# A change to a kernel

A Trainium2 kernel in Tile for eight cores. Each change is traced through the code before it is run; then its result is given, and at the end why.

## The inputs

From the reference program:

~~~python
D_MODEL = 1024
BATCH = 1
SEQ = 1024
DEPTH = 1
GRID_W = 64
CTX_LEN = 256
N_MIXERS = 3
NORM_EPS = 1e-6
MOD_CHUNKS = 6
SHORT_CONV_WIDTH = 4
SHORT_CONV_PAD = (2, 1)
LRU_WIDTH = 1280
LRU_BLOCKS = 10
LRU_BLOCK = LRU_WIDTH // LRU_BLOCKS
RG_C = 8.0
HGRN_HEAD_DIM = 128
HGRN_HEADS = D_MODEL // HGRN_HEAD_DIM
HGRN_CHUNK = 32
SSD_INNER = 2 * D_MODEL
SSD_HEAD_DIM = 64
SSD_HEADS = SSD_INNER // SSD_HEAD_DIM
SSD_GROUPS = 8
SSD_HPG = SSD_HEADS // SSD_GROUPS
SSD_STATE = 128
SSD_BC = SSD_GROUPS * SSD_STATE
SSD_CONV_DIM = SSD_INNER + 2 * SSD_BC
SSD_CHUNK = 64
FFN_HIDDEN = 2816
FFN_CONV = 3
kernel_name = 'hybrid_rglru_hgrn2_ssd_convffn_dit'
~~~

The reference program's inputs, by name, type and shape, before any split over the cores:

~~~text
x: bfloat16 [1, 1024, 1024]
c: bfloat16 [1, 1024]
ctx: bfloat16 [1, 256, 1024]
c_ctx: bfloat16 [1024]
mod_w: bfloat16 [1, 1024, 6144]
mod_b: bfloat16 [1, 6144]
ffn_w_up: bfloat16 [1, 1024, 5632]
ffn_conv_w: bfloat16 [1, 3, 3, 5632]
ffn_conv_b: bfloat16 [1, 5632]
ffn_w_down: bfloat16 [1, 2816, 1024]
lru_w_in: bfloat16 [1, 1024, 2560]
lru_conv_w: bfloat16 [1, 4, 1280]
lru_conv_b: bfloat16 [1, 1280]
lru_gate_w: bfloat16 [1, 2, 2, 10, 128, 128]
lru_gate_b: bfloat16 [1, 2, 2, 10, 128]
lru_lambda: bfloat16 [1, 2, 1280]
lru_w_out: bfloat16 [1, 1280, 1024]
hgrn_lb_logits: bfloat16 [1, 2, 1024]
hgrn_w_in: bfloat16 [0, 1024, 5120]
hgrn_norm_w: bfloat16 [0, 128]
hgrn_w_out: bfloat16 [0, 1024, 1024]
ssd_w_in: bfloat16 [0, 1024, 6208]
ssd_conv_w: bfloat16 [0, 4, 4096]
ssd_conv_b: bfloat16 [0, 4096]
ssd_dt_bias: bfloat16 [0, 2, 32]
ssd_a_log: bfloat16 [0, 2, 32]
ssd_d: bfloat16 [0, 32]
ssd_norm_w: bfloat16 [0, 2048]
ssd_w_out: bfloat16 [0, 2048, 1024]
final_norm_w: bfloat16 [1024]
~~~

## The kernel

This version passes the check below.

~~~python
import numpy as np
import ml_dtypes
from concourse import mybir
import concourse.bass as bass
BF = mybir.dt.bfloat16
F32 = mybir.dt.float32
A = mybir.ActivationFunctionType
O = mybir.AluOpType
G = [list(range(8))]
EPS = 1e-6
def input_shard_spec():
    ax = ("core_a", "core_b", "hbm")
    return {"x": (None, ax, None), "ctx": (None, ax, None)}
def _tables():
    t = np.zeros((128, 192), np.float32)
    t[:, :128] = np.eye(128)
    t[:, 128:160] = np.tile(np.eye(32), (4, 1))
    for dx in range(3):
        for par, rows in enumerate(((3, 0, None, 6), (0, None, 6, 3))):
            for pr, r in enumerate(rows):
                if r is not None:
                    t[r + dx, 160 + 13 * par + 3 * pr + dx] = 1.0
    t[9, 172] = 1.0
    t[9, 185] = 1.0
    return t.astype(ml_dtypes.bfloat16)
def kernel(tc, ins, outs):
    nc = tc.nc
    out = outs[0]
    V, S, P, T, SY = nc.vector, nc.scalar, nc.gpsimd, nc.tensor, nc.sync
    tab = nc.inline_tensor(_tables(), name="tab")
    gb_dram = nc.dram_tensor("gb_dram", [8, 32, 128], BF)
    m2_dram = nc.dram_tensor("m2_dram", [8, 1, 512], BF)
    per = tc.sbuf_pool(name="per", bufs=1)
    pool = per.__enter__()
    bigp = tc.sbuf_pool(name="bigp", bufs=1)
    bp = bigp.__enter__()
    def at(kb, shape, dt, name):
        return bp.tile(shape, dt, name=name, offset=int(kb * 1024))
    ident = pool.tile([128, 192], BF, name="ident")
    eye32 = ident[:, 128:160]
    r1 = pool.tile([16, 128], BF, name="r1")
    rmb = pool.tile([2, 128], BF, name="rmb")
    r2 = pool.tile([18, 128], BF, name="r2")
    mb2 = pool.tile([1, 512], BF, name="mb2")
    gw = pool.tile([128, 4, 128], BF, name="gw")
    gwb = pool.tile([128, 4, 32], BF, name="gwb")
    sel = pool.tile([128, 32], BF, name="sel")
    xown = pool.tile([128, 1024], BF, name="xown")
    frow = pool.tile([10, 704], BF, name="frow")
    mw1 = at(145.5, [128, 8, 256], BF, "mw1")
    mw2 = at(102, [128, 8, 512], BF, "mw2")
    wx = at(128, [128, 8, 256], BF, "wx")
    wy = at(132, [128, 8, 160], BF, "wy")
    wup = at(68, [128, 8, 704], BF, "wup")
    cown = at(157.5, [32, 1024], BF, "cown")
    ms = tc.manual_schedule()
    ms.__enter__()
    SY.dma_start(out=xown[:], in_=ins["x"][0, :, :])
    SY.dma_start(out=cown[:], in_=ins["ctx"][0, :, :])
    S.dma_start(out=r1[0:8, :], in_=ins["c"][0, :].rearrange("(k p) -> k p", p=128))
    S.dma_start(out=r1[8:16, :], in_=ins["c_ctx"][:].rearrange("(k p) -> k p", p=128))
    S.dma_start(out=ident[:], in_=tab[:, :])
    pid = SY.partition_id()
    ppid = P.partition_id()
    hq = pid // 4
    phq = ppid // 4
    warm = pool.tile([128, 1], F32, name="warm")
    V.memset(warm[:], 0.0)
    th = pool.tile([128, 16], F32, name="th")
    S.activation(out=th[:, 0:1], in_=warm[:], func=A.Tanh)
    spid = S.partition_id()
    P.dma_start(out=rmb[:], in_=ins["mod_b"][0, bass.ds(256 * ppid, 256)].rearrange("(k p) -> k p", p=128))
    SY.dma_start(out=mw1[:], in_=ins["mod_w"][0, :, bass.ds(256 * pid, 256)].rearrange("(k p) f -> p k f", p=128))
    wv = ins["lru_w_in"][0]
    S.dma_start(out=wx[:, :, 0:128], in_=wv[:, bass.ds(1280 + 128 * spid, 128)].rearrange("(k p) f -> p k f", p=128))
    SY.dma_start(out=wx[:, :, 128:256], in_=wv[:, bass.ds(2304 + 128 * hq, 128)].rearrange("(k p) f -> p k f", p=128))
    gbv = ins["lru_gate_b"][0].rearrange("d g k c -> (d g) (k c)")
    P.dma_start(out=r2[0:4, :], in_=ins["lru_conv_w"][0, :, bass.ds(128 * ppid, 128)])
    P.dma_start(out=r2[4:5, :], in_=ins["lru_conv_b"][0:1, bass.ds(128 * ppid, 128)])
    P.dma_start(out=r2[5:9, :], in_=gbv[:, bass.ds(128 * ppid, 128)])
    P.dma_start(out=r2[9:11, :], in_=ins["lru_lambda"][0, :, bass.ds(128 * ppid, 128)])
    SY.dma_start(out=r2[11:15, :], in_=ins["lru_conv_w"][0, :, bass.ds(1024 + 128 * hq, 128)])
    SY.dma_start(out=r2[15:16, :], in_=ins["lru_conv_b"][0:1, bass.ds(1024 + 128 * hq, 128)])
    gbv2 = ins["lru_gate_b"][0].rearrange("d g k c -> g d (k c)")
    SY.dma_start(
        out=r2[16:17, :].rearrange("o (g d c) -> o g d c", g=2, d=2),
        in_=gbv2[:, :, bass.ds(1024 + 32 * pid, 32)].unsqueeze(0),
    )
    for g in range(2):
        SY.dma_start(
            out=r2[17:18, 64 * g : 64 * g + 64].rearrange("o (d c) -> o d c", d=2),
            in_=ins["lru_lambda"][0:1, :, bass.ds(1024 + 32 * pid, 32)],
        )
    fv = ins["ffn_conv_w"][0].rearrange("a b (e f) -> (a b) e f", e=2)
    SY.dma_start(out=frow[0:9, :].rearrange("t (e f) -> t e f", e=2), in_=fv[:, :, bass.ds(352 * pid, 352)])
    fb = ins["ffn_conv_b"][0:1, :].rearrange("o (e f) -> o e f", e=2)
    SY.dma_start(out=frow[9:10, :].rearrange("t (e f) -> t e f", e=2), in_=fb[:, :, bass.ds(352 * pid, 352)])
    gwv = ins["lru_gate_w"][0].rearrange("d g k i j -> (d g) k i j")
    def mixer_loads():
        SY.dma_start(out=gw[:], in_=gwv[:, bass.ds(pid, 1), :, :].rearrange("e o i j -> i (e o) j"))
        SY.dma_start(
            out=gwb[:],
            in_=gwv[:, bass.ds(8 + hq, 1), :, bass.ds(32 * (pid % 4), 32)].rearrange("e o i j -> i (e o) j"),
        )
        SY.dma_start(out=sel[:], in_=tab[:, bass.ds(32 * (pid % 4), 32)])
        SY.dma_start(out=wy[:, :, 0:128], in_=wv[:, bass.ds(128 * pid, 128)].rearrange("(k p) f -> p k f", p=128))
        SY.dma_start(out=wy[:, :, 128:160], in_=wv[:, bass.ds(1024 + 32 * pid, 32)].rearrange("(k p) f -> p k f", p=128))
        SY.dma_start(out=mb2[:], in_=ins["mod_b"][0:1, bass.ds(2048 + 512 * pid, 512)])
        SY.dma_start(out=mw2[:], in_=ins["mod_w"][0, :, bass.ds(2048 + 512 * pid, 512)].rearrange("(k p) f -> p k f", p=128))
        for e in range(2):
            SY.dma_start(
                out=wup[:, :, 352 * e : 352 * e + 352],
                in_=ins["ffn_w_up"][0, :, bass.ds(2816 * e + 352 * pid, 352)].rearrange("(k p) f -> p k f", p=128),
            )
        SY.dma_start(out=wout[0][:], in_=ins["lru_w_out"][0, 0:640, :].rearrange("(k p) f -> p k f", p=128))
    wout = [at(92 + 10 * h, [128, 5, 1024], BF, f"wout{h}") for h in range(2)]
    with tc.psum_pool(name="ps1", bufs=1) as pp:
        def bank(name="pb", dt=F32):
            return pp.tile([128, 512], F32, name=name, tag="pb", bufs=8)
        def bankbf():
            return pp.tile([128, 1024], BF, name="pbb", tag="pb", bufs=8)
        def heat(n_, rhs):
            pw_ = bank("heat")
            for _ in range(n_):
                T.matmul(pw_[:], lhsT=ident[:, 0:128], rhs=rhs, start=True, stop=True)
        ss = pool.tile([128, 2], F32, name="ss")
        V.memset(ss[:], 1.0)
        nhalf = pool.tile([128, 2], F32, name="nhalf")
        V.memset(nhalf[:], -0.5)
        quarter = pool.tile([128, 1], F32, name="quarter")
        V.memset(quarter[:], 0.25 * (1.0 + 2.0**-22))
        junk = at(159.5, [128, 1024], BF, "junk")
        junk2 = at(161.5, [32, 1024], BF, "junk2")
        S.activation(out=junk[:], in_=xown[:], func=A.Square, accum_out=ss[:, 0:1])
        c1 = pool.tile([128, 18], F32, name="c1")
        ps = bank()
        T.matmul(ps[:, 0:16], lhsT=r1[:], rhs=ident[0:16, 0:16], start=True, stop=True)
        T.matmul(ps[:, 16:18], lhsT=rmb[:], rhs=ident[0:2, 0:2], start=True, stop=True)
        V.tensor_copy(out=c1[:, 0:16], in_=ps[:, 0:16])
        S.activation(out=th[:], in_=c1[:, 0:16], func=A.Tanh, scale=0.5)
        V.tensor_tensor_reduce(out=junk2[:], in0=cown[:], in1=cown[:], scale=1.0, scalar=0.0, op0=O.mult, op1=O.add, accum_out=ss[0:32, 1:2])
        V.tensor_scalar(out=ss[:], in0=ss[:], scalar1=1.0 / 1024, scalar2=EPS, op0=O.mult, op1=O.add)
        P.tensor_tensor(out=ss[:], in0=ss[:], in1=nhalf[:], op=O.pow)
        V.tensor_scalar(out=th[:], in0=th[:], scalar1=0.5, scalar2=0.5, op0=O.mult, op1=O.add)
        sil = pool.tile([128, 2, 8], BF, name="sil")
        V.tensor_tensor(out=sil[:].rearrange("p v k -> p (v k)"), in0=th[:], in1=c1[:, 0:16], op=O.mult)
        V.tensor_copy(out=c1[:, 16:18], in_=ps[:, 16:18])
        psm = bank()
        for i in range(2):
            for k in range(8):
                T.matmul(psm[:, 2 * i : 2 * i + 2], lhsT=mw1[:, k, 128 * i : 128 * i + 128], rhs=sil[:, :, k], start=(k == 0), stop=(k == 7))
        xs = at(163.5, [128, 1024], BF, "xs")
        cs = at(165.5, [32, 1024], BF, "cs")
        V.tensor_scalar(out=xs[:], in0=xown[:], scalar1=ss[:, 0:1], scalar2=None, op0=O.mult)
        V.tensor_scalar(out=cs[:], in0=cown[:], scalar1=ss[0:32, 1:2], scalar2=None, op0=O.mult)
        md = pool.tile([128, 2, 2], F32, name="md")
        V.tensor_tensor(out=md[:], in0=psm[:, 0:4].rearrange("p (i v) -> p i v", v=2), in1=c1[:, 16:18].unsqueeze(2).to_broadcast([128, 2, 2]), op=O.add)
        xg = [at(167.5 + 1.25 * h, [128, 4, 160], BF, f"xg{h}") for h in range(2)]
        pts = [bankbf() for _ in range(2)]
        for h in range(2):
            for k in range(4):
                kk = 4 * h + k
                T.transpose(pts[h][:, 128 * k : 128 * k + 128], xs[:, 128 * kk : 128 * kk + 128], ident[:, 0:128])
            for k in range(4):
                kk = 4 * h + k
                T.transpose(pts[h][:, 512 + 32 * k : 544 + 32 * k], cs[:, 128 * kk : 128 * kk + 128], ident[0:32, 0:32])
            V.tensor_copy(out=xg[h][:, :, 0:128], in_=pts[h][:, 0:512].rearrange("p (k f) -> p k f", k=4))
            S.activation(out=xg[h][:, :, 128:160], in_=pts[h][:, 512:640].rearrange("p (k f) -> p k f", k=4), func=A.Identity)
        heat(7, xs[:, 0:512])
        mall = pool.tile([128, 8, 4], F32, name="mall")
        xall = [at(48 + 10 * h, [128, 8, 4, 160], BF, f"xall{h}") for h in range(2)]
        with tc.collective(replica_groups=G, shared_outs=[mall[:], xall[0][:], xall[1][:]], sems=3) as cc:
            n = [0, 0, 0]
            n[0] = cc.remote_dma_broadcast_einops(mall[:], md[:].rearrange("p i v -> p (i v)"), remote_sem=cc.sems[0], repeat="R p f -> S p R f")
            for h in range(2):
                n[1 + h] = cc.remote_dma_broadcast_einops(
                    xall[h][:].rearrange("p r k t -> p r (k t)"), xg[h][:].rearrange("p k t -> p (k t)"), remote_sem=cc.sems[1 + h], repeat="R p f -> S p R f"
                )
            cc.wait_inc(cc.sems[0], n[0], acquire=[mall[:]])
            for h in range(2):
                cc.wait_inc(cc.sems[1 + h], n[1 + h], acquire=[xall[h][:]])
        mv = mall[:].rearrange("p r (i v) -> p (r i) v", v=2)
        def xlat(k, r0, nr):
            return xall[k // 4][:, r0 : r0 + nr, k % 4, 0:128]
        def xctx(k):
            return xall[k // 4][:, :, k % 4, 128:160]
        V.tensor_copy(out=gw[0:1, 0, 0:1], in_=xg[1][0:1, 0, 0:1])
        mixer_loads()
        ps = bank()
        c2 = pool.tile([128, 18], F32, name="c2")
        T.matmul(ps[:, 0:18], lhsT=r2[:], rhs=ident[0:18, 0:18], start=True, stop=True)
        V.tensor_copy(out=c2[:], in_=ps[:, 0:18])
        lam = pool.tile([128, 3], F32, name="lam")
        lt = pool.tile([128, 3], F32, name="lt")
        nc4 = pool.tile([128, 3], F32, name="nc4")
        V.tensor_copy(out=lam[:, 0:2], in_=c2[:, 9:11])
        V.tensor_copy(out=lam[:, 2:3], in_=c2[:, 17:18])
        S.activation(out=lt[:], in_=lam[:], func=A.Abs)
        S.activation(out=lt[:], in_=lt[:], func=A.Exp, scale=-1.0)
        S.activation(out=lt[:], in_=lt[:], func=A.Ln, bias=1.0)
        S.activation(out=th[:, 0:1], in_=warm[:], func=A.Tanh)
        gbh = pool.tile([128, 5], F32, name="gbh")
        V.tensor_scalar(out=gbh[:, 0:4], in0=c2[:, 5:9], scalar1=0.5, scalar2=None, op0=O.mult)
        V.tensor_scalar(out=gbh[:, 4:5], in0=c2[:, 16:17], scalar1=0.5, scalar2=None, op0=O.mult)
        V.tensor_scalar(out=lam[:], in0=lam[:], scalar1=-1.0, scalar2=0.0, op0=O.mult, op1=O.max)
        sh = pool.tile([128, 8, 2], BF, name="sh")
        V.tensor_copy(out=sh[:], in_=mv[:, 0:8, :])
        sc1 = pool.tile([128, 8, 2], F32, name="sc1")
        V.tensor_scalar(out=sc1[:], in0=mv[:, 8:16, :], scalar1=1.0, scalar2=None, op0=O.add)
        wl = at(134.75, [128, 8, 416], BF, "wl")
        wc = at(141.5, [128, 8, 256], BF, "wc")
        for k in range(8):
            V.tensor_scalar(out=wl[:, k, 0:256], in0=wx[:, k, :], scalar1=sc1[:, k, 0:1], scalar2=None, op0=O.mult)
            V.tensor_scalar(out=wc[:, k, :], in0=wx[:, k, :], scalar1=sc1[:, k, 1:2], scalar2=None, op0=O.mult)
        cdiag = pool.tile([128, 8, 128], BF, name="cdiag")
        for w in range(2):
            for k in range(4):
                V.tensor_scalar(out=cdiag[:, 4 * w + k, :], in0=ident[:, 0:128], scalar1=c2[:, 11 * w + k : 11 * w + k + 1], scalar2=None, op0=O.mult)
        V.tensor_tensor(out=lt[:], in0=lt[:], in1=lam[:], op=O.add)
        V.tensor_scalar(out=nc4[:], in0=lt[:], scalar1=-4.0, scalar2=None, op0=O.mult)
        psb = bank()
        for w in range(2):
            for k in range(8):
                T.matmul(psb[:, 2 * w : 2 * w + 2], lhsT=wx[:, k, 128 * w : 128 * w + 128], rhs=sh[:, k, :], start=(k == 0), stop=(k == 7))
        bias = pool.tile([128, 8], F32, name="bias")
        V.tensor_copy(out=bias[:, 0:4], in_=psb[:, 0:4])
        PAIRS = [(0, 1), (2, 3), (4, 5), (6, 7), (8, 9), (10, 21), (11, 12), (13, 14), (15, 16), (17, 18), (19, 20)]
        fdg = at(79.25, [128, 11, 3, 4, 32], BF, "fdg")
        def build_fdg(b0, b1):
            for b in range(b0, b1):
                P.tensor_tensor(
                    out=fdg[:, b, :, :, :].rearrange("p x r c -> p r x c"),
                    in0=eye32.unsqueeze(1).unsqueeze(1).to_broadcast([128, 4, 3, 32]),
                    in1=fw[:, b, 0:12].rearrange("p (r x) -> p r x", x=3).unsqueeze(3).to_broadcast([128, 4, 3, 32]),
                    op=O.mult,
                )
        CH = [(0, 512, 2), (512, 512, 514), (1024, 256, 1029)]
        px = [[None] * 3, [None] * 3]
        def xproj(w, h, cis=(0, 1, 2)):
            for ci in cis:
                t0, n, b0 = CH[ci]
                if h == 0:
                    px[w][ci] = bank()
                for k in range(4 * h, 4 * h + 4):
                    if t0 == 1024:
                        lw, rh = wc[:, k, 128 * w : 128 * w + 128], xctx(k)
                    else:
                        lw, rh = wl[:, k, 128 * w : 128 * w + 128], xlat(k, t0 // 128, 4)
                    T.matmul(px[w][ci][:, 0:n], lhsT=lw, rhs=rh, start=(k == 0), stop=(k == 7))
                if h == 1:
                    c = 2 * w + (1 if t0 == 1024 else 0)
                    V.tensor_scalar(out=xbs[w][:, b0 : b0 + n], in0=px[w][ci][:, 0:n], scalar1=bias[:, c : c + 1], scalar2=None, op0=O.add)
        xbs, xc3s = [], []
        for w in range(2):
            xb = at(165.5 + 2.75 * w, [128, 1288], BF, f"xb{w}")
            P.memset(xb[:, 0:2], 0.0)
            P.memset(xb[:, 1026:1029], 0.0)
            P.memset(xb[:, 1285:1288], 0.0)
            xbs.append(xb)
            xc3s.append(at(171 + 3 * w, [128, 1280], BF, f"xc{w}"))
        def conv1(w, ci):
            cb = c2[:, 4:5] if w == 0 else c2[:, 15:16]
            t0, n, b0 = CH[ci]
            pc = bank()
            for k in range(4):
                T.matmul(pc[:, 0:n], lhsT=cdiag[:, 4 * w + k, :], rhs=xbs[w][:, b0 - 2 + k : b0 - 2 + k + n], start=(k == 0), stop=(k == 3))
            o = 0 if t0 == 1024 else 256 + t0
            V.tensor_scalar(out=xc3s[w][:, o : o + n], in0=pc[:, 0:n], scalar1=cb, scalar2=None, op0=O.add)
        trs = [at(32 + 5 * u, [128, 1280], F32, f"tr{u}") for u in range(3)]
        gxs = [at(149.5 + 2.5 * u, [128, 1280], BF, f"gx{u}") for u in range(3)]
        avs = [None, None, None]
        tis = [at(157.5 + 2.5 * u, [128, 1280], BF, f"ti{u}") for u in range(2)] + [at(162.5, [128, 1280], BF, "sq2u")]
        def expo(u):
            np_ = 64 if u == 2 else 128
            avs[u] = at(112 + 5 * u, [128, 1280], F32, f"av{u}")
            S.activation(out=avs[u][0:np_, :], in_=trs[u][0:np_, :], func=A.Exp, scale=nc4[0:np_, u : u + 1], bias=nc4[0:np_, u : u + 1])
            P.tensor_tensor(out=trs[u][0:np_, :], in0=avs[u][0:np_, :], in1=avs[u][0:np_, :], op=O.mult)
        def gateA(u, ci):
            t0, n, b0 = CH[ci]
            src = 0 if t0 == 1024 else 256 + t0
            o = src if u == 0 else t0
            rh = xc3s[0][:, src : src + n]
            pr = bank()
            T.matmul(pr[:, 0:n], lhsT=gw[:, 2 * u, :], rhs=rh, start=True, stop=True)
            S.activation(out=trs[u][:, o : o + n], in_=pr[:, 0:n], func=A.Tanh, scale=0.5, bias=gbh[:, 2 * u : 2 * u + 1])
            pi = bank()
            T.matmul(pi[:, 0:n], lhsT=gw[:, 2 * u + 1, :], rhs=rh, start=True, stop=True)
            S.activation(out=tis[u][:, o : o + n], in_=pi[:, 0:n], func=A.Tanh, scale=0.5, bias=gbh[:, 2 * u + 1 : 2 * u + 2])
        def gxA(u):
            if u == 0:
                V.scalar_tensor_tensor(out=gxs[0][:], in0=tis[0][:], scalar=1.0, in1=xc3s[0][:], op0=O.add, op1=O.mult)
            else:
                V.scalar_tensor_tensor(out=gxs[1][:, 0:1024], in0=tis[1][:, 0:1024], scalar=1.0, in1=xc3s[0][:, 256:1280], op0=O.add, op1=O.mult)
                V.scalar_tensor_tensor(out=gxs[1][:, 1024:1280], in0=tis[1][:, 1024:1280], scalar=1.0, in1=xc3s[0][:, 0:256], op0=O.add, op1=O.mult)
        BCH = [(0, 256, 0, 0), (256, 512, 256, 768), (768, 512, 768, 256)]
        def gateB(ci):
            n0, n, fs, bs = BCH[ci]
            xc = xc3s[1]
            fr, br = xc[:, fs : fs + n], xc[:, bs : bs + n][:, ::-1]
            pr = bank()
            psl = bank()
            for g in range(2):
                for d in range(2):
                    T.matmul(pr[64 * g + 32 * d : 64 * g + 32 * d + 32, 0:n], lhsT=gwb[:, 2 * d + g, :], rhs=(br if d else fr), start=True, stop=True, tile_position=(0, 64 * g + 32 * d))
            for d in range(2):
                T.matmul(psl[64 + 32 * d : 96 + 32 * d, 0:n], lhsT=sel[:], rhs=(br if d else fr), start=True, stop=True, tile_position=(0, 64 + 32 * d))
            S.activation(out=trs[2][:, n0 : n0 + n], in_=pr[:, 0:n], func=A.Tanh, scale=0.5, bias=gbh[:, 4:5])
            V.scalar_tensor_tensor(out=gxs[2][0:64, n0 : n0 + n], in0=trs[2][64:128, n0 : n0 + n], scalar=1.0, in1=psl[64:128, 0:n], op0=O.add, op1=O.mult)
        xproj(0, 0)
        xproj(0, 1, (2, 0, 1))
        for k in range(8):
            P.tensor_scalar(out=wl[:, k, 256:416], in0=wy[:, k, :], scalar1=sc1[:, k, 0:1], scalar2=None, op0=O.mult)
        xproj(1, 0, (2,))
        conv1(0, 2)
        xproj(1, 0, (0,))
        conv1(0, 0)
        gateA(0, 2)
        conv1(0, 1)
        gateA(1, 2)
        gateA(0, 0)
        xproj(1, 0, (1,))
        pcf = bank()
        for P_, bl in enumerate(PAIRS):
            for q in range(2):
                for r in range(2):
                    c0 = 64 * q + 32 * r
                    T.matmul(
                        pcf[c0 : c0 + 32, 13 * P_ : 13 * P_ + 13],
                        lhsT=frow[:, 32 * bl[q] : 32 * bl[q] + 32],
                        rhs=ident[0:10, 160 + 13 * r : 173 + 13 * r],
                        start=True,
                        stop=True,
                        tile_position=(0, c0),
                    )
        fw = pool.tile([128, 11, 13], BF, name="fw")
        V.tensor_copy(out=fw[:].rearrange("p b t -> p (b t)"), in_=pcf[:, 0:143])
        fcb = pool.tile([128, 6, 2], F32, name="fcb")
        b1 = pcf[:, 0:143].rearrange("p (b t) -> p b t", t=13)
        for q in range(2):
            V.tensor_copy(out=fcb[0:64, 0:6, q], in_=b1[64 * q : 64 * q + 64, 0:11:2, 12])
            V.tensor_copy(out=fcb[64:128, 0:5, q], in_=b1[64 * q : 64 * q + 64, 1:10:2, 12])
        V.tensor_copy(out=fcb[64:128, 5, 1:2], in_=b1[64:128, 5, 12:13])
        build_fdg(0, 4)
        gateA(0, 1)
        expo(0)
        gateA(1, 0)
        xproj(1, 1, (2, 0, 1))
        gateA(1, 1)
        expo(1)
        conv1(1, 2)
        conv1(1, 0)
        conv1(1, 1)
        gxA(0)
        for ci in range(3):
            gateB(ci)
        expo(2)
        gxA(1)
        psb2 = bank()
        for k in range(8):
            T.matmul(psb2[:, 0:2], lhsT=wy[:, k, 0:128], rhs=sh[:, k, :], start=(k == 0), stop=(k == 7))
        for k in range(8):
            T.matmul(psb2[0:32, 2:4], lhsT=wy[:, k, 128:160], rhs=sh[:, k, :], start=(k == 0), stop=(k == 7))
        psr = bank()
        for k in range(8):
            T.matmul(psr[0:1, :], lhsT=sil[:, 0, k : k + 1], rhs=mw2[:, k, :], start=(k == 0), stop=(k == 7))
        V.tensor_copy(out=bias[:, 4:6], in_=psb2[:, 0:2])
        for j in range(4):
            V.tensor_copy(out=bias[32 * j : 32 * j + 32, 6:7], in_=psb2[0:32, 2:3])
        md2 = pool.tile([1, 512], BF, name="md2")
        V.tensor_tensor(out=md2[:], in0=psr[0:1, :], in1=mb2[:], op=O.add)
        pyb = bank()
        for k in range(8):
            for j in range(4):
                T.matmul(pyb[32 * j : 32 * j + 32, 0:256], lhsT=wl[:, k, 384:416], rhs=xlat(k, 2 * j, 2), start=(k == 0), stop=(k == 7), tile_position=(0, 32 * j))
        pya = []
        for t0 in (0, 512):
            py = bank()
            for k in range(8):
                T.matmul(py[:], lhsT=wl[:, k, 256:384], rhs=xlat(k, t0 // 128, 4), start=(k == 0), stop=(k == 7))
            pya.append(py)
        with tc.collective(replica_groups=G, shared_outs=[m2_dram[:, :, :]], sems=1) as cc:
            n = cc.remote_dma_broadcast_einops(m2_dram[:, :, :], md2[:], remote_sem=cc.sems[0], repeat="R p f -> S R p f")
            cc.wait_inc(cc.sems[0], n, acquire=[m2_dram[:, :, :]])
        m2 = m2_dram[:, :, :].rearrange("r o f -> (r o f)")
        gbc1 = at(145.5, [128, 1024], BF, "gbc1")
        gbc2 = at(147.5, [128, 256], BF, "gbc2")
        r3 = pool.tile([16, 128], BF, name="r3")
        SY.dma_start(out=wout[1][:], in_=ins["lru_w_out"][0, 640:1280, :].rearrange("(k p) f -> p k f", p=128))
        SY.dma_start(out=gbc1[:], in_=m2[0:1024].unsqueeze(0).to_broadcast([128, 1024]))
        SY.dma_start(out=r3[:], in_=m2[1024:3072].rearrange("(k p) -> k p", p=128))
        fnw = pool.tile([128, 256], BF, name="fnw")
        for c in range(4):
            SY.dma_start(out=gbc2[32 * c : 32 * c + 32, :], in_=m2[3072 + 256 * c : 3328 + 256 * c].unsqueeze(0).to_broadcast([32, 256]))
            SY.dma_start(out=fnw[32 * c : 32 * c + 32, :], in_=ins["final_norm_w"][256 * c : 256 * c + 256].unsqueeze(0).to_broadcast([32, 256]))
        fold = pool.tile([128, 4, 32], F32, name="fold")
        P.tensor_copy(out=fold[:], in_=eye32.unsqueeze(1).to_broadcast([128, 4, 32]))
        epsc = pool.tile([128, 1], F32, name="epsc")
        P.memset(epsc[:], EPS)
        for u in (0, 2, 1):
            np_ = 64 if u == 2 else 128
            S.activation(out=tis[u][0:np_, :], in_=trs[u][0:np_, :], func=A.Sqrt, scale=-0.25, bias=quarter[0:np_, :])
        hs = [at(2.5 * u, [128, 1280], BF, f"hh{u}") for u in range(3)]
        gya = at(165.5, [128, 1024], BF, "gya")
        gyb = at(167.5, [32, 1024], BF, "gyb")
        hb2 = at(169.5, [32, 1024], BF, "hb2")
        gB = at(173.5, [32, 1024], BF, "gB")
        gA = at(171.5, [128, 1024], BF, "gA")
        for j in range(4):
            S.activation(out=gyb[:, 256 * j : 256 * j + 256], in_=pyb[32 * j : 32 * j + 32, 0:256], func=A.Gelu_apprx_tanh, bias=bias[32 * j : 32 * j + 32, 6:7])
        V.tensor_tensor(out=gxs[0][:], in0=gxs[0][:], in1=tis[0][:], op=O.mult)
        V.tensor_tensor_scan(out=hs[0][:], data0=avs[0][:], data1=gxs[0][:], initial=0.0, op0=O.mult, op1=O.add)
        P.tensor_tensor(out=gxs[1][:], in0=gxs[1][:], in1=tis[1][:], op=O.mult)
        V.tensor_tensor(out=gxs[2][0:64, :], in0=gxs[2][0:64, :], in1=tis[2][0:64, :], op=O.mult)
        V.tensor_tensor_scan(out=hs[2][0:64, :], data0=avs[2][0:64, :], data1=gxs[2][0:64, :], initial=0.0, op0=O.mult, op1=O.add)
        for e in range(2):
            S.activation(out=gya[:, 512 * e : 512 * e + 512], in_=pya[e][:], func=A.Gelu_apprx_tanh, bias=bias[:, 4:5])
        S.activation(out=hb2[:], in_=hs[2][32:64, 256:1280][:, ::-1], func=A.Identity)
        V.tensor_tensor_scan(out=hs[1][:, ::-1], data0=avs[1][:, ::-1], data1=gxs[1][:, ::-1], initial=0.0, op0=O.mult, op1=O.add)
        V.tensor_tensor(out=gA[:], in0=hs[0][:, 256:1280], in1=hs[1][:, 0:1024], op=O.add)
        V.tensor_tensor(out=gA[:], in0=gA[:], in1=gya[:], op=O.mult)
        V.tensor_tensor(out=gB[:], in0=hs[2][0:32, 256:1280], in1=hb2[:], op=O.add)
        V.tensor_tensor(out=gB[:], in0=gB[:], in1=gyb[:], op=O.mult)
        heat(12, hs[1][:, 0:512])
        build_fdg(4, 11)
        gall = at(136, [128, 2, 128], BF, "gall")
        gallA = at(138.5, [128, 8, 128], BF, "gallA")
        with tc.collective(replica_groups=G, shared_outs=[gallA[:], gb_dram[:, :, :]], sems=2) as cc:
            n0 = cc.remote_dma_broadcast_einops(gallA[:], gA[:].rearrange("c (s t) -> c s t", s=8), remote_sem=cc.sems[0], rearrange="R c S t -> S c R t")
            n1 = cc.remote_dma_broadcast_einops(gb_dram[:, :, :], gB[:].rearrange("c (s t) -> c s t", s=8), remote_sem=cc.sems[1], rearrange="R c S t -> S R c t")
            cc.wait_inc(cc.sems[0], n0, acquire=[gallA[:]])
            cc.wait_inc(cc.sems[1], n1, acquire=[gb_dram[:, :, :]])
        SY.dma_start(out=gall[:], in_=gb_dram[:, :, :].rearrange("(h q) c t -> (q c) h t", h=2))
        wd = [at(16 * g, [128, 8, 1024], BF, f"wd{g}") for g in range(3)]
        wdv = ins["ffn_w_down"][0].rearrange("(r c) f -> c r f", r=8)
        def loadwd(g, h, after):
            m = 128 if g < 2 else 96
            V.tensor_copy(out=wd[g][0:1, 4 * h, 0:1], in_=after)
            SY.dma_start(out=wd[g][0:m, 4 * h : 4 * h + 4, :], in_=wdv[128 * g : 128 * g + m, 4 * h : 4 * h + 4, :])
        pr3 = bank()
        T.matmul(pr3[:, 0:16], lhsT=r3[:], rhs=ident[0:16, 0:16], start=True, stop=True)
        m3 = pool.tile([128, 16], F32, name="m3")
        V.tensor_copy(out=m3[:, 0:8], in_=pr3[:, 0:8])
        V.tensor_scalar(out=m3[:, 8:16], in0=pr3[:, 8:16], scalar1=1.0, scalar2=None, op0=O.add)
        loadwd(0, 0, gallA[0:1, 0, 0:1])
        loadwd(0, 1, gallA[0:1, 0, 0:1])
        x1 = at(149.5, [128, 1024], F32, "x1")
        tmp = at(153.5, [128, 1024], F32, "tmp")
        junk3 = at(161.5, [128, 1024], BF, "junk3")
        sq2 = pool.tile([128, 4], F32, name="sq2")
        pos = [bank() for _ in range(2)]
        for part in (range(8), range(8, 10)):
            for hf in range(2):
                for i in part:
                    lt_ = gall[:, i - 8, :] if i >= 8 else gallA[:, i, :]
                    T.matmul(pos[hf][:], lhsT=lt_, rhs=wout[i // 5][:, i % 5, 512 * hf : 512 * hf + 512], start=(i == 0), stop=(i == 9))
        ub = at(48, [128, 11, 9, 66], BF, "ub")
        P.memset(ub[:, :, :, 0:1], 0.0)
        P.memset(ub[:, :, :, 65:66], 0.0)
        for q in range(2):
            P.memset(ub[64 * q : 64 * q + 32, :, 8, 1:65], 0.0)
            P.memset(ub[64 * q + 32 : 64 * q + 64, :, 0, 1:65], 0.0)
        S.activation(out=th[:, 0:1], in_=warm[:], func=A.Sqrt)
        sl = [slice(0, 512), slice(512, 1024)]
        for hf in range(2):
            V.tensor_tensor(out=tmp[:, sl[hf]], in0=pos[hf][:], in1=gbc1[:, sl[hf]], op=O.mult)
            (P if hf == 0 else V).tensor_tensor(out=x1[:, sl[hf]], in0=tmp[:, sl[hf]], in1=xown[:, sl[hf]], op=O.add)
            S.activation(out=junk3[:, sl[hf]], in_=x1[:, sl[hf]], func=A.Square, accum_out=sq2[:, hf : hf + 1])
        V.tensor_scalar(out=sq2[:, 2:3], in0=sq2[:, 0:1], scalar1=1.0 / 1024, scalar2=EPS, op0=O.mult, op1=O.add)
        S.activation(out=sq2[:, 3:4], in_=sq2[:, 1:2], func=A.Sqrt, scale=1.0 / 1024, bias=sq2[:, 2:3])
        V.reciprocal(out=sq2[:, 2:3], in_=sq2[:, 3:4])
        S.activation(out=th[:, 0:1], in_=warm[:], func=A.Silu)
        x1n = at(140.5, [128, 1024], BF, "x1n")
        h2 = [at(142.5 + hf, [128, 4, 128], BF, f"h2{hf}") for hf in range(2)]
        h2all = [at(112 + 8 * hf, [128, 8, 4, 128], BF, f"h2all{hf}") for hf in range(2)]
        for hf in range(2):
            V.tensor_scalar(out=x1n[:, sl[hf]], in0=x1[:, sl[hf]], scalar1=sq2[:, 2:3], scalar2=None, op0=O.mult)
        for hf in range(2):
            pt = bankbf()
            for k in range(4):
                kk = 4 * hf + k
                T.transpose(pt[:, 128 * k : 128 * k + 128], x1n[:, 128 * kk : 128 * kk + 128], ident[:, 0:128])
            for k in range(4):
                kk = 4 * hf + k
                if hf == 0:
                    V.tensor_scalar(out=h2[hf][:, k, :], in0=pt[:, 128 * k : 128 * k + 128], scalar1=m3[:, 8 + kk : 9 + kk], scalar2=m3[:, kk : kk + 1], op0=O.mult, op1=O.add)
                else:
                    S.activation(out=h2[hf][:, k, :], in_=pt[:, 128 * k : 128 * k + 128], func=A.Identity, scale=m3[:, 8 + kk : 9 + kk], bias=m3[:, kk : kk + 1])
        heat(9, x1n[:, 0:512])
        with tc.collective(replica_groups=G, shared_outs=[h2all[0][:], h2all[1][:]], sems=2) as cc:
            n = [
                cc.remote_dma_broadcast_einops(
                    h2all[hf][:].rearrange("p r k t -> p r (k t)"), h2[hf][:].rearrange("p k t -> p (k t)"), remote_sem=cc.sems[hf], repeat="R p f -> S p R f"
                )
                for hf in range(2)
            ]
            for hf in range(2):
                cc.wait_inc(cc.sems[hf], n[hf], acquire=[h2all[hf][:]])
        for g in (1, 2):
            for h in range(2):
                loadwd(g, h, h2[1][0:1, 3, 0:1])
        x1h = pool.tile([128, 4, 256], F32, name="x1h")
        for s_ in range(4):
            for c in range(4):
                P.tensor_copy(out=x1h[32 * c : 32 * c + 32, s_, :], in_=x1[32 * s_ : 32 * s_ + 32, 256 * c : 256 * c + 256])
    with tc.psum_pool(name="ps2", bufs=1) as pp:
        NB = [4, 4, 3]
        def newpu():
            return pp.tile([128, 512], F32, name="pu", tag="pu", bufs=4)
        def upmm(pu, P_, hf):
            for k in range(4 * hf, 4 * hf + 4):
                for q in range(2):
                    for r in range(2):
                        b = PAIRS[P_][q]
                        c0 = 64 * q + 32 * r
                        T.matmul(
                            pu[c0 : c0 + 32, :],
                            lhsT=wup[:, k, 32 * b : 32 * b + 32],
                            rhs=h2all[hf][:, :, k - 4 * hf, 64 * r : 64 * r + 64],
                            start=(k == 0),
                            stop=(k == 7),
                            tile_position=(0, c0),
                        )
        def upevict(pu, P_):
            for q in range(2):
                for r in range(2):
                    c0 = 64 * q + 32 * r
                    src = pu[c0 : c0 + 32, :].rearrange("p (g w) -> p g w", w=64)
                    dst = ub[c0 : c0 + 32, P_, r : r + 8, 1:65]
                    if q == 0:
                        S.activation(out=dst, in_=src, func=A.Identity)
                    else:
                        V.tensor_copy(out=dst, in_=src)
        def up(P_):
            pu = newpu()
            upmm(pu, P_, 0)
            upmm(pu, P_, 1)
            upevict(pu, P_)
        CT = {
            (0, 0): [(0, 0, 0), (1, 0, 0), (0, 1, 1), (1, 1, 1)],
            (0, 1): [(0, 0, 2), (1, 0, 2), (0, 1, 3), (1, 1, 3)],
            (0, 2): [(0, 0, 4), (1, 0, 4), (0, 1, 5)],
            (1, 0): [(0, 0, 6), (1, 0, 6), (0, 1, 7), (1, 1, 7)],
            (1, 1): [(0, 0, 8), (1, 0, 8), (0, 1, 9), (1, 1, 9)],
            (1, 2): [(0, 0, 10), (1, 0, 10), (1, 1, 5)],
        }
        ga = [at(92 + 2 * g, [128, 2, 512], BF, f"ga{g}") for g in range(3)]
        gg = [at(98 + 2 * g, [128, 2, 512], BF, f"gg{g}") for g in range(3)]
        gr = [at(104 + 2 * g, [128, 8, 128], BF, f"gr{g}") for g in range(3)]
        def conv(e, g):
            pc = pp.tile([128, 2, 512], F32, name="pc", tag="pc", bufs=2)
            for it in range(6):
                ps_, dx = it % 2, it // 2
                for (q, p, P_) in CT[e, g]:
                    T.matmul(
                        pc[64 * p : 64 * p + 64, q, :],
                        lhsT=fdg[64 * q : 64 * q + 64, P_, dx, 2 * ps_ : 2 * ps_ + 2, :].rearrange("p r c -> p (r c)"),
                        rhs=ub[64 * q : 64 * q + 64, P_, ps_ : ps_ + 8, dx : dx + 64],
                        start=(it == 0),
                        stop=(it == 5),
                        tile_position=(64 * q, 64 * p),
                    )
            if e == 0:
                for q in range(2):
                    m = 64 if (g, q) == (2, 1) else 128
                    S.activation(out=ga[g][0:m, q, :], in_=pc[0:m, q, :], func=A.Silu, bias=fcb[0:m, g, q : q + 1])
                return
            for (p0, p1, q, qa) in [(0, 128, 0, 0), (0, 128, 1, 1)] if g < 2 else [(0, 64, 0, 0), (0, 64, 1, 1), (64, 128, 1, 0)]:
                V.scalar_tensor_tensor(
                    out=gg[g][p0:p1, qa, :], in0=pc[p0:p1, q, :], scalar=fcb[p0:p1, 3 + g, q : q + 1], in1=ga[g][p0:p1, qa, :], op0=O.add, op1=O.mult
                )
            with tc.collective(replica_groups=G, shared_outs=[gr[g][:]], sems=1) as cc:
                n = 0
                for b in range(NB[g]):
                    p, q = b // 2, b % 2
                    n += cc.remote_dma_broadcast_einops(
                        gr[g][32 * b : 32 * b + 32],
                        gg[g][64 * p : 64 * p + 64, q, :],
                        remote_sem=cc.sems[0],
                        rearrange="R (r c) (S x) -> S c R (r x)",
                        sizes={"r": 2, "S": 8},
                    )
                cc.wait_inc(cc.sems[0], n, acquire=[gr[g][:]])
        def down(s_, g):
            m = 32 * NB[g]
            for r in range(8):
                for c in range(4):
                    T.matmul(
                        pd[s_][32 * c : 32 * c + 32, 0:256],
                        lhsT=gr[g][0:m, r, 32 * s_ : 32 * s_ + 32],
                        rhs=wd[g][0:m, r, 256 * c : 256 * c + 256],
                        start=(g == 0 and r == 0),
                        stop=(g == 2 and r == 7),
                        tile_position=(0, 32 * c),
                    )
        ov = out[0].rearrange("(r s t) (c d) -> s c t r d", s=4, t=32, c=4)
        s4 = pool.tile([128, 12], F32, name="s4")
        x2s = [at(153.5 + s_, [128, 256], F32, f"x2{s_}") for s_ in range(4)]
        tms = [at(157.5 + s_, [128, 256], F32, f"tm{s_}") for s_ in range(4)]
        jk = at(161.5, [128, 256], BF, "jk")
        obs = [at(162 + 0.5 * s_, [128, 256], BF, f"ob{s_}") for s_ in range(4)]
        oalls = [at(112 + 4 * s_, [128, 8, 256], BF, f"oall{s_}") for s_ in range(4)]
        psum_ = [None] * 4
        def ep_x2(s_):
            V.tensor_tensor(out=tms[s_][:], in0=pd[s_][:, 0:256], in1=gbc2[:], op=O.mult)
            V.tensor_tensor(out=x2s[s_][:], in0=tms[s_][:], in1=x1h[:, s_, :], op=O.add)
            S.activation(out=jk[:], in_=x2s[s_][:], func=A.Square, accum_out=s4[:, s_ : s_ + 1])
        def ep_sum(s_):
            psum_[s_] = pp.tile([128, 2, 512], F32, name="pc", tag="pc", bufs=2)
            T.matmul(psum_[s_][:, 0, 0:1], lhsT=fold[:].rearrange("p r c -> p (r c)"), rhs=s4[:, s_ : s_ + 1], start=True, stop=True)
        def ep_rs(s_):
            S.activation(out=s4[:, 4 + s_ : 5 + s_], in_=psum_[s_][:, 0, 0:1], func=A.Sqrt, scale=1.0 / 1024, bias=epsc[:])
        def ep_out(s_):
            V.reciprocal(out=s4[:, 8 + s_ : 9 + s_], in_=s4[:, 4 + s_ : 5 + s_])
            V.scalar_tensor_tensor(out=obs[s_][:], in0=x2s[s_][:], scalar=s4[:, 8 + s_ : 9 + s_], in1=fnw[:], op0=O.mult, op1=O.mult)
            with tc.collective(replica_groups=G, shared_outs=[oalls[s_][:]], sems=1) as cc:
                n = cc.remote_dma_broadcast_einops(oalls[s_][:], obs[s_][:], remote_sem=cc.sems[0], repeat="R p f -> S p R f")
                cc.wait_inc(cc.sems[0], n, acquire=[oalls[s_][:]])
            for c in range(4):
                (S if s_ == 3 and c % 2 else SY).dma_start(out=ov[s_, c], in_=oalls[s_][32 * c : 32 * c + 32, :, :])
        first = (0, 1, 6, 7)
        pus = [newpu() for _ in first]
        for pu, P_ in zip(pus, first):
            upmm(pu, P_, 0)
        for pu, P_ in zip(pus, first):
            upmm(pu, P_, 1)
            upevict(pu, P_)
        up(2)
        up(3)
        conv(0, 0)
        up(8)
        up(9)
        conv(1, 0)
        up(4)
        up(5)
        conv(0, 1)
        up(10)
        conv(1, 1)
        pd = [pp.tile([128, 512], F32, name=f"pd{s_}", tag="pu", bufs=4) for s_ in range(4)]
        conv(0, 2)
        down(0, 0)
        down(1, 0)
        conv(1, 2)
        S.activation(out=th[:, 0:1], in_=warm[:], func=A.Sqrt)
        down(0, 1)
        down(1, 1)
        down(2, 0)
        down(2, 1)
        down(0, 2)
        ep_x2(0)
        down(1, 2)
        ep_x2(1)
        down(2, 2)
        ep_sum(0)
        ep_rs(0)
        ep_x2(2)
        ep_out(0)
        down(3, 0)
        down(3, 1)
        ep_sum(1)
        ep_rs(1)
        ep_out(1)
        down(3, 2)
        ep_sum(2)
        ep_rs(2)
        ep_x2(3)
        ep_out(2)
        ep_sum(3)
        ep_rs(3)
        ep_out(3)
    ms.__exit__(None, None, None)
    bigp.__exit__(None, None, None)
    per.__exit__(None, None, None)
~~~

## The check

Each version is built for the chip and then run in the instruction-level simulator with its race detector on. The run must end, and the outputs must be finite and agree with the reference within bounds. A version can fail by a data race, a semaphore race, a deadlock, NaN or inf, wrong values, a read of memory that it has not written, or a refusal by the build. The simulator fills memory that was never written with NaN and refuses most reads of bytes that still belong to an earlier tile. Tile gives a tile its slot at its first write; tiles of one tag take their slots in the order in which the code first writes them, while other ready work may be reordered; a deadlock over slots is found when the kernel is built.

## Change 1, to the kernel above

~~~diff
--- before.py
+++ after.py
@@ -2,6 +2,7 @@
 import ml_dtypes
 from concourse import mybir
 import concourse.bass as bass
+from concourse.libnrt import PhysicalAddress, get_dma_mask_from_physical, logical_to_physical_core_id
 BF = mybir.dt.bfloat16
 F32 = mybir.dt.float32
 A = mybir.ActivationFunctionType
@@ -612,11 +613,6 @@
         def ep_out(s_):
             V.reciprocal(out=s4[:, 8 + s_ : 9 + s_], in_=s4[:, 4 + s_ : 5 + s_])
             V.scalar_tensor_tensor(out=obs[s_][:], in0=x2s[s_][:], scalar=s4[:, 8 + s_ : 9 + s_], in1=fnw[:], op0=O.mult, op1=O.mult)
-            with tc.collective(replica_groups=G, shared_outs=[oalls[s_][:]], sems=1) as cc:
-                n = cc.remote_dma_broadcast_einops(oalls[s_][:], obs[s_][:], remote_sem=cc.sems[0], repeat="R p f -> S p R f")
-                cc.wait_inc(cc.sems[0], n, acquire=[oalls[s_][:]])
-            for c in range(4):
-                (S if s_ == 3 and c % 2 else SY).dma_start(out=ov[s_, c], in_=oalls[s_][32 * c : 32 * c + 32, :, :])
         first = (0, 1, 6, 7)
         pus = [newpu() for _ in first]
         for pu, P_ in zip(pus, first):
@@ -667,6 +663,24 @@
         ep_sum(3)
         ep_rs(3)
         ep_out(3)
+        with tc.collective(replica_groups=G, shared_outs=[o_[:] for o_ in oalls], sems=4) as cc:
+            for arm in tc.SwitchCoreId([mybir.EngineType.Pool]):
+                rank, node = arm.logical % 8, arm.node_id_4
+                def phys(lg):
+                    return logical_to_physical_core_id(lg, node, trn_type="TRN2")
+                base = arm.logical - rank
+                to = phys(base)
+                pa = PhysicalAddress.from_phys(to, node_id=node)
+                mask = get_dma_mask_from_physical(phys(arm.logical), to)
+                total = sum(bin(get_dma_mask_from_physical(phys(base + r), to)).count("1") for r in range(8))
+                for s_ in range(4):
+                    cc.remote_dma(oalls[s_][:, rank, :], obs[s_][:], remote_sem=cc.sems[s_], pid=pa.pnc, routing_id=pa.rid, dma_engine_mask=mask)
+                if rank == 0:
+                    for s_ in range(4):
+                        cc.wait_inc(cc.sems[s_], total, acquire=[oalls[s_][:]])
+        for s_ in range(4):
+            for c in range(4):
+                (S if s_ == 3 and c % 2 else SY).dma_start(out=ov[s_, c], in_=oalls[s_][32 * c : 32 * c + 32, :, :])
     ms.__exit__(None, None, None)
     bigp.__exit__(None, None, None)
     per.__exit__(None, None, None)
~~~

### Trace

1. Hunks in order.
 - Import: adds `PhysicalAddress`, `get_dma_mask_from_physical` and `logical_to_physical_core_id`.
 - `ep_out`: drops the per-`s_` collective (one semaphore, broadcast `obs[s_]` to `oalls[s_]`, `wait_inc`) and its four stores to `ov[s_, c]`. It keeps the reciprocal and the multiply into `obs[s_]`.
 - Tail, after `ep_out(3)`: one collective with `sems=4` over all four `oalls`. It holds a per-core switch on the Pool engine with four `cc.remote_dma` calls to the core at `base`, and a wait under `if rank == 0`.
 - Then 16 stores `ov[s_, c]` from `oalls[s_]`, on SY, with S for `s_ == 3` and odd `c`.
 - No PSUM bank and no pool tag changes.

2. Imported names. `PhysicalAddress.from_phys(to, node_id=node)` yields `pa`, whose `pnc` and `rid` go to `cc.remote_dma`. The bodies of these helpers, and of `tc.SwitchCoreId`, are not printed. No signature can be checked here, so nothing rests on them.

3. Removed block. What went with it? Four waits `cc.wait_inc(cc.sems[0], n, acquire=[oalls[s_][:]])`, executed by every core, and a broadcast with `repeat="R p f -> S p R f"`. That broadcast put all eight ranks' 256 columns into `oalls[s_]` on every core. After the change a core's `oalls` is filled only by what the new block sends to it.

4. `obs` lifetime. `obs[s_]` are at 162, 162.5, 163 and 163.5 KiB, each 256 BF16, or 512 bytes. They are now held until the tail instead of being sent at once. Does anything overwrite them? `jk` is at 161.5 KiB and spans 512 bytes, ending at 162. `tms[3]` is at 160.5 and ends at 161.5. No later tile touches 162 to 164, so the sources survive; this closes.

5. Source and destination shapes. `oalls[s_][:, rank, :]` is [128, 256] of a [128, 8, 256] tile, and `obs[s_]` is [128, 256], both BF16. Both sides are SBUF, and the Trainium skill allows DMA between SBUFs of different cores. Rank 0 fills row 0, rank 3 row 3, rank 7 row 7. On the destination core all eight rows of every `oalls[s_]` are filled.

6. Where does the data land? `base = arm.logical - rank` is the group's rank 0, and `to = phys(base)`. For logical 0 the target is core 0. For logical 3, `rank` is 3, `base` is 0, and the target is core 0. For logical 7 the same. Every `remote_dma` thus targets core 0, and none writes an `oalls` of cores 1 to 7.

7. Semaphore count. `total` sums, over `r` from 0 to 7, the set bits of the mask for the path `phys(base + r)` to `to`. Sender `r` uses that same mask, since its `arm.logical` equals `base + r`. Can two transfers for different `s_` meet one wait? Each `s_` has its own `cc.sems[s_]`, so the increments are separate. The skill says a DMA's participating engines each post +1 when their data lands, so a sum over engines is the plausible full count. Whether `remote_dma` posts exactly one per mask bit is not printed; it is left open.

8. Can the wait hang? Rank 0 waits four times on Pool, after its own four sends are issued. The printed lines of the arms show no cycle. The receiver's 112 to 128 KiB also held `h2all`, whose last reader is `upmm` for `P_` = 10. The collective lists all `oalls` in `shared_outs`, as the old one listed each, which is where readiness of the receiver is expressed. All eight cores enter the collective, so that exchange has all its members.

9. Stores on rank 0. The stores read `oalls[s_][32 * c : 32 * c + 32, :, :]`. The bytes come from the eight remote writes, acquired by `wait_inc` in the rank 0 arm before the stores in program order. On this core the written rows cover partitions 0 to 127 and rows 0 to 7, so every byte read has a writer.

10. Stores on the other cores. Are they inside the `if rank == 0`? The loop `for s_ in range(4): for c in range(4):` is at the level of the `with`, outside `SwitchCoreId`. So cores 1 to 7 also run all 16 stores. Take core 3, `s_` = 0, `c` = 0: SY reads partitions 0 to 31, all eight rows, of `oalls[0]` at 112 KiB.

11. Who wrote those bytes on core 3 under the name `oalls[0]`? By step 6 core 3's send wrote core 0's row 3. No core sent to core 3. No local instruction in the printed code writes `oalls`; the old broadcast was its only writer. Not even the core's own row 3 is filled locally.

12. What do the bytes hold? `oalls[0]` spans 112 to 116 KiB, `oalls[1]` to 120, `oalls[2]` to 124, `oalls[3]` to 128. Earlier `at(112 + 8 * hf, ...)` placed `h2all[0]` at 112 to 120 and `h2all[1]` at 120 to 128, both filled by the third collective, and before that `avs` and `wout[1]` lay partly there. On core 3 the stores therefore read bytes of `h2all` tiles, or bytes declared new and never filled. The checker refuses both kinds of read.

13. Could the result be harmless because only core 0's output is taken? The stores on cores 1 to 7 still execute in the same run, and the check counts a read of unwritten memory regardless of which output is compared. If stale bytes were let through, seven cores would store normalised hidden values in place of the result, which would be wrong values wherever those outputs are compared.

14. Ranking. The Pool-side wait exists only in one arm, so on cores 1 to 7 the stores also have no arrival to wait for; but with every `remote_dma` targeting core 0 there is nothing incoming for them to race with. The certain fault, on any schedule, is the read of `oalls` on seven cores. The forecast is that the run stops at such a store for reading another tile's or never-written bytes; wrong values is the second possibility, and a pass would need the harness to ignore the other cores altogether.

Verdict before the run: it reads memory that it has not written, or goes out of bounds (chance of passing: 14 in 100).

### Result

The version read memory that it had not written, or went out of bounds.

~~~text
concourse.bass_interp.WorkerFailure: Worker process crashed during simulation: 7 (exit code 1), 8 (exit code 1)
Worker 7 raised RuntimeError: Attempt to read data for sbuf tensor oall0_894 (id: 126) accessed memory that's potentially conflicting with
- h2all0_804 (line 39, id: 100)
(The other workers' errors are in this exception's `raised`, and on stderr.)
~~~

## Trying a fix

Steps 10 to 12 found this fault: worker 7's read of `oall0` conflicts with `h2all0`, both at 112 KiB, because `to` names core 0 alone. Letting the stores run only where the eight rows arrive keeps the gather; for this cure all sixteen need the guard.

~~~diff
--- before.py
+++ after.py
@@ -679,7 +679,9 @@
                     for s_ in range(4):
                         cc.wait_inc(cc.sems[s_], total, acquire=[oalls[s_][:]])
-        for s_ in range(4):
-            for c in range(4):
-                (S if s_ == 3 and c % 2 else SY).dma_start(out=ov[s_, c], in_=oalls[s_][32 * c : 32 * c + 32, :, :])
+        for arm in tc.SwitchCoreId([mybir.EngineType.Pool]):
+            if arm.logical % 8 == 0:
+                for s_ in range(4):
+                    for c in range(4):
+                        P.dma_start(out=ov[s_, c], in_=oalls[s_][32 * c : 32 * c + 32, :, :])
     ms.__exit__(None, None, None)
     bigp.__exit__(None, None, None)
~~~

Only the core that receives all eight rows now reads `oalls`, after the join and its announced count, so the conflicting read disappears. The stores move to Pool because the switch covers Pool. Two risks remain: `total` may not equal the increments that arrive, and seven cores leave `out` unwritten, which fails if the check compares every core's output. The second risk weighs most. Chance of passing: 50 in 100.

The patched version passed the check.

The run confirms that the read of `oalls` on seven cores was the fault and that the count in `total` is met in the simulator; the patched version was not run on a chip. The patch cures the fault and keeps the gather. Seven cores now leave `out` unwritten, which the check accepted. It gives up the split of the stores over SY and S. Sending to all eight cores would instead fill every `out`, but that takes back the gather.

## Why change 1 failed

The deciding rule comes from the check: most reads of bytes that still belong to an earlier tile are refused, those of these stores among them, whichever core makes them. Before change 1 a broadcast with `repeat="R p f -> S p R f"` wrote every core's `oalls[s_]` before its stores.

Stale SBUF bytes are readable on a chip, so likely only the checker objects, provided the other cores' outputs are ignored there (not run).

The trace in hindsight. Steps 6, 10 and 11 decided it. Step 3, "executed by every core", is false: by default `cc.wait_inc` executes nothing and only announces a count. Step 8, "Rank 0 waits four times on Pool", is false for the same reason, and so is "Pool-side wait" in step 14. The stores come after the join of the arms, so on ranks 1 to 7 they do wait for the largest count over the arms, but the join pads their count up to it and no data comes with it. Step 12, "filled by the third collective": `h2all` is filled by the fourth, after those for `mall`/`xall`, `m2_dram` and `gallA`/`gb_dram`. Step 12, "`wout[1]` lay partly there": it spans 102 to 112 KiB and ends where `oalls[0]` begins. Step 7's one increment per mask bit and step 2's helpers rested on left-out code. Step 13's concern for the other cores' outputs did not bear on the check: the patched version stores nothing on seven cores and passed.

To carry over. When a broadcast becomes sends to one core, list every later read of the destination that the other cores still execute, and on each of them find a writer for those bytes or guard the read so that the core does not execute it.
